# A change to a kernel

A Trainium2 kernel in raw Bass. Each change is traced through the code before it is run; then its result is given, and at the end why.

## The inputs

From the reference program:

~~~python
D_MODEL = 1024
BATCH = 1
SEQ = 256
DEPTH = 2
MLA_HEADS = 8
MLA_NOPE = 64
MLA_ROPE = 32
MLA_QK = MLA_NOPE + MLA_ROPE
MLA_V = 64
MLA_Q_RANK = 384
MLA_KV_RANK = 256
ROPE_BASE = 10000.0
Q_BLOCK = 128
GLA_HEADS = 4
GLA_DK = 64
GLA_DV = 128
GLA_GATE_RANK = 16
GLA_TAU = 16.0
GLA_CHUNK = 64
S5_CH = 512
S5_GROUP = 16
S5_GROUPS = S5_CH // S5_GROUP
S5_STATE = 64
S5_DT_MIN = 0.001
S5_DT_MAX = 0.1
N_BRANCH = 3
BRANCH_W = 512
D_FF = 4 * D_MODEL
EPS = 1e-6
IN_SIZES = (MLA_Q_RANK, MLA_KV_RANK, MLA_ROPE,
            GLA_HEADS * GLA_DK, GLA_HEADS * GLA_DK, GLA_HEADS * GLA_DV, GLA_GATE_RANK, GLA_HEADS * GLA_DV,
            S5_CH,
            N_BRANCH * D_MODEL)
D_IN = sum(IN_SIZES)
DEPTH_2 = 1
HEAD_DIM = 64
HEADS_PER_GROUP = 8
DILATED_GROUPS = ((128, 1), (512, 4), (2048, 16))
N_GROUPS = len(DILATED_GROUPS)
N_ATTN_HEADS = N_GROUPS * HEADS_PER_GROUP
ATTN_W = N_ATTN_HEADS * HEAD_DIM
ATTN_OUT_W = HEADS_PER_GROUP * HEAD_DIM
BLOCK = 128
RMS_EPS = 1e-6
def setup_inputs(seed=0):
    out = dict(first_inputs(seed))
    for name, value in second_inputs(seed + 1).items():
        if name != "x":
            out[name + "_2"] = value
    return out
def setup_inputs(seed=0):
    import zlib
    import numpy as np
    out = dict(_drawn_inputs(seed))
    spreads = {}
    factors = {'mla_q_norm_g': 8.0,
     'mla_kv_norm_g': 8.0,
     'mla_q_head_g': 8.0,
     'mla_k_head_g': 8.0,
     'gla_b_gate': 2.752,
     'gla_out_g': 5.876,
     's5_lam_re': 64.0,
     's5_b_re': 3.423,
     's5_b_im': 3.375,
     's5_c_re': 3.444,
     's5_c_im': 3.448,
     's5_b_glu': 48.772,
     'gate_b': 8.0,
     'rel_bias_table_2': 8.005,
     'b_glu_2': 18.075,
     'b_dw_2': 9.731,
     'b_conv_ln_2': 18.719,
     'b_conv_out_2': 12.407,
     'g_post_ffn_2': 8.524,
     'g_pre_mix_2': 6.216,
     'g_conv_ln_2': 6.663,
     'g_post_mix_2': 7.252}
    for name, (base, spread) in spreads.items():
        noise = np.random.default_rng([zlib.crc32(name.encode()), seed]).standard_normal(out[name].shape)
        drawn = base * np.exp(spread * noise) if base else spread * noise
        out[name] = __import__('jax').numpy.asarray(drawn.astype(out[name].dtype))
    for name, factor in factors.items():
        out[name] = (out[name] * factor).astype(out[name].dtype)
    return out
~~~

## The kernel

This version passes the check below. Parts that the changes do not touch are left out, as marked.

~~~python
import numpy as np
P = 128
T = 256
NT = T // P
DM = 1024
KD = DM // P
DEPTH = 2
HEADS, NOPE, ROPE, VD = 8, 64, 32, 64
QK = NOPE + ROPE
QR, KVR = 384, 256
GH, GDK, GDV, GRANK, CHUNK = 4, 64, 128, 16, 64
S5C, S5G, S5I, S5N = 512, 32, 16, 64
SJ = S5G * S5N // P
# ... lines 14 to 26 left out
Z_TILES = 19
# ... lines 28 to 32 left out
ROWS = {}
def _rows():
    at = 0
# ... lines 36 to 39 left out
        ROWS[name] = (at, n)
# ... lines 41 to 43 left out
def shape_constants():
    f = np.float32
    parts, where, at = [], {}, 0
# ... lines 47 to 109 left out
def build(nc, A, consts_dram, oneh_dram, where, out_dram, scratch):
# ... lines 111 to 118 left out
    NS = len(SLABS)
    I_Z, I_GV, I_GATE, I_UQ, I_GLU, I_UKV = 0, 19, 23, 39, 43, 45
    I_BRC, I_BRB, I_BRA, I_OUT, I_FF = 47, 55, 63, 67, 75
# ... lines 122 to 130 left out
    with ctx:
        def sb(name, shape, dt=f32, c=ctx):
            return c.enter_context(nc.sbuf_tensor(name, shape, dt))
        def sem(name):
            return ctx.enter_context(nc.semaphore(name))
# ... lines 136 to 140 left out
        sq = sb("sq", [P, KD, T])
# ... lines 142 to 151 left out
        rows = sb("rows", [P, P])
        cols = sb("cols", [P, P])
        def C(name, p0=0, p1=P):
            at, n = where[name]
            return cst[p0:p1, at:at + n]
        first = ExitStack()
        Z = sb("Z", [P, Z_TILES + 1, T], c=first)
        gv = sb("gv", [P, NT, BR], c=first)
        G = sb("G", [P, 3 * KD, T], c=first)
        AR = sb("AR", [P, 8192], c=first)
        WK = sb("WK", [P, 4608], c=first)
        o_hi = sb("o_hi", [P, 5, T], f32r, c=first)
        o_lo = sb("o_lo", [P, 5, T], f32r, c=first)
        dtr = sb("dtr", [SJ, 2 + P], c=first)
# ... lines 166 to 173 left out
        wg = Z[0:GRANK, Z_TILES, :]
# ... lines 175 to 177 left out
        Vt = AR[:, 4096:5120].rearrange("p (b n) -> p b n", b=NT)
# ... lines 179 to 197 left out
        ps = ctx.enter_context(nc.psum_tensor("ps", [P, 8 * 512], f32))
        def bank(i):
            return ps[:, 512 * i:512 * i + 512]
        def pair(i):
            return bank(i).rearrange("p (a t) -> p a t", a=2)
        PG = [bank(i) for i in range(PG_BANKS)]
        PY = bank(3)
        PA = [bank(4 + i) for i in range(4)]
# ... lines 206 to 209 left out
        used = sig("used", NS, 1)
# ... lines 211 to 215 left out
        vec_in = sig("vec_in", 16 * (len(ROWS) + 2))
# ... lines 217 to 221 left out
        sq_ok = sig("sq_ok", 2)
        ss_ok = sig("ss_ok", 2)
# ... lines 224 to 226 left out
        hl_ok = sig("hl_ok", 3)
# ... lines 228 to 244 left out
        pt_ok = sig("pt_ok", 8)
        pv_ps = sig("pv_ps", 4)
        gates_t = sig("gates_t", 2)
        oh_pair = sig("oh_pair", 4)
        ol_pair = sig("ol_pair", 4)
# ... lines 250 to 283 left out
        x_end = sig("x_end", 1, 1)
# ... lines 285 to 289 left out
        def col(name, i=0, p0=0, p1=P):
            at = ROWS[name][0] + i
# ... lines 292 to 297 left out
        L = DEPTH
        J_GLU, J_Q, J_K, J_V, J_GATE, J_AO, J_CO, J_MO, J_FF = 0, 16, 28, 40, 52, 68, 72, 80, 88
        V_GLU, V_Q, V_K, V_V, V_GATE, V_FF = 0, 8, 14, 20, 26, 34
        NC2 = FFN2 // 256
        second = ExitStack()
        q2 = sb("q2", [P, 12, T], c=second)
        k2 = sb("k2", [P, 12, T], c=second)
        v2 = sb("v2", [P, NT, ATTN_W], c=second)
# ... lines 306 to 309 left out
        o2_hi = sb("o2_hi", [P, 4, T], f32r, c=second)
        o2_lo = sb("o2_lo", [P, 4, T], f32r, c=second)
        Sb = [sb(f"Sb{i}", [P, 768], c=second) for i in range(2)]
        PT2 = [sb(f"PT2{i}", [P, 768], c=second) for i in range(2)]
# ... lines 314 to 317 left out
        oneh = PT2[0][0:99, 0:384]
        tabl = PT2[0][0:99, 384:408]
        brow = PT2[1][0:24, 0:384]
        wdw = q2[0:CONVW, 0:4, :].rearrange("p a t -> p (a t)")
# ... lines 322 to 324 left out
        tab_in = sig("tab_in", 0)
        vec2_in = sig("vec2_in", 0)
        brow_ps = sig("brow_ps", 0)
        brow_ok = sig("brow_ok", 0)
        brow_out = sig("brow_out", 0)
        bb_in = sig("bb_in", 0)
        cols2_ps = sig("cols2_ps", 0)
# ... lines 332 to 334 left out
        s2_rd = sig("s2_rd", 0)
# ... lines 336 to 339 left out
        pt2_ok = sig("pt2_ok", 0)
        pv2_ps = sig("pv2_ps", 0)
        o2h_ok = sig("o2h_ok", 0)
        o2l_ok = sig("o2l_ok", 0)
# ... lines 344 to 364 left out
        def col2(name, i=0):
            at = ROWS2[name][0] + i
            return cols[:, at:at + 1]
# ... lines 368 to 370 left out
        def up2_at(c):
            return J_FF if c == 0 else J_FF + 6 * c - 2
        def down2_at(c):
# ... lines 374 to 397 stand in the diff
                    band = bass.AP(scratch.tensor, 0, [[1, P], [384, 24], [1, 2 * P]])
                    sp.dma_start(BB[:, :, :], band).then_inc(bb_in.s, 16)
            sp.wait_ge(fin_ok.s, 1)
            sp.dma_start(out_dram[0].rearrange("(b p) n -> p b n", p=P), out_v).then_inc(stored.s, 16)
            sp.wait_ge(stored.s, 16)
        def pool_second(pool):
            for i in range(N2):
                _, _, kt, _, n = SL2[i]
                pool.wait_ge(hi_done.s, hi_done(L, i + 1))
                pool.wait_ge(used.s, used(L, max(i - RING + 1, 0)))
                nc.gpsimd.tensor_tensor(out=w_lo[i % RING][:, 0:kt * n], in0=raw[i % RING][:, 0:kt * n],
                                        in1=w_hi[i % RING][:, 0:kt * n], op=ALU.subtract).then_inc(lo_done.s, 1)
        def act_second(act):
# ... lines 411 to 417 left out
            def prep(upto):
                while ready[0] < min(upto, N2):
                    i = ready[0]
                    _, _, kt, _, n = SL2[i]
                    act.wait_ge(loaded[i % RING].s, loaded[i % RING](L, 16 * (i // RING + 1)))
                    act.wait_ge(used.s, used(L, max(i - RING + 1, 0)))
                    A_(w_hi[i % RING][:, 0:kt * n], raw[i % RING][:, 0:kt * n], ACT.Copy).then_inc(hi_done.s, 1)
                    ready[0] += 1
            def evacuate(u, last, writes):
                prep(last + RING)
                act.wait_ge(used.s, used(L, last + 1))
# ... lines 429 to 436 left out
            def pre_norm(k, slab):
                A_(sq[:, :, :], xT[:, :, :], ACT.Square).then_inc(sq_ok.s, 1)
                prep(slab)
                act.wait_ge(ss_ok.s, ss_ok(L, k))
                rms(PA[0][:, 0:T], DM, rs[:, 0:T]).then_inc(rs_ok.s, 1)
                act.wait_ge(hf_ok.s, hf_ok(L, 1 if k == 1 else 4))
                A_(h_hi[:, :, :], sq[:, :, :], ACT.Copy).then_inc(hh_ok.s, 1)
            def post_norm(k):
                A_(sq[:, :, :], PAall.rearrange("p (a t) -> p a t", t=T), ACT.Square).then_inc(post_sq.s, 1)
                act.wait_ge(post_ss.s, k)
                rms(PY[:, 0:T], DM, rs[:, 0:T]).then_inc(post_rs.s, 1)
            act.wait_ge(x_end.s, x_end(L, 0))
            pre_norm(1, 2)
            act.wait_ge(cols2_ok.s, 1)
            for j in range(KD):
                b = pair((V_GLU + j) % 3)
                if j >= 2:
                    act.wait_ge(glu_ok.s, j - 1)
                evacuate(V_GLU + j, J_GLU + 2 * j + 1, [
# ... lines 456 to 458 left out
            for r, (V0, J0, dst) in enumerate(((V_Q, J_Q, q2), (V_K, J_K, k2))):
                for u in range(6):
                    src = PG[(V0 + u) % 3].rearrange("p (n c) -> p n c", c=P)
                    d = dst[:, 2 * u:2 * u + 2, :].rearrange("p a t -> p (a t)").rearrange("p (n c) -> p n c", c=P)
                    evacuate(V0 + u, J0 + 2 * u + 1, [(d, src if r else reverse(src), ACT.Copy, {})])
            for u in range(6):
                evacuate(V_V + u, J_V + 2 * u + 1,
                         [(v2[:, :, 256 * u:256 * u + 256], pair((V_V + u) % 3), ACT.Copy, {})])
            def gate(u):
                evacuate(V_GATE + u, J_GATE + 2 * u + 1,
                         [(G2[:, 2 * u:2 * u + 2, :], pair((V_GATE + u) % 3), ACT.Tanh, dict(scale=0.5))])
            def exps(n):
                w = 3 * P * (n % 2 + 1)
# ... lines 472 to 490 stand in the diff
            act.wait_ge(xc_ok.s, 1)
            A_(sq[:, :, :], CA[:, :, :], ACT.Square).then_inc(lsq_ok.s, 1)
            act.wait_ge(ln_ps.s, 1)
            rms(PY[:, 0:T], DM, rs[:, 0:T], "eps_ln").then_inc(ln_rs.s, 1)
# ... lines 495 to 501 left out
            act.wait_ge(hf_ok.s, hf_ok(L, 2))
            A_(h_hi[:, :, :], CA[:, :, :], ACT.Copy, scale=0.5).then_inc(hh_ok.s, 1)
            prep(J_MO + 2)
            act.wait_ge(hf_ok.s, hf_ok(L, 3))
            A_(h_hi[:, :, :], G2[:, 0:KD, :], ACT.Copy, scale=0.5).then_inc(hh_ok.s, 1)
            prep(J_FF + 2)
            act.wait_ge(used.s, used(L, J_MO + KD))
            post_norm(1)
            act.wait_ge(post_ok.s, 1)
            pre_norm(2, J_FF + 2)
            for c in range(NC2):
# ... lines 513 to 516 left out
                if c == 0:
                    act.wait_ge(o2l_ok.s, 4)
# ... lines 519 to 522 left out
            act.wait_ge(used.s, used(L, N2))
            post_norm(2)
        def dve_second(dve):
# ... lines 526 to 531 left out
            def tt(out, a, b, op):
                return V.tensor_tensor(out=out, in0=a, in1=b, op=op)
            def stt(out, a, s, b, op0, op1):
                return V.scalar_tensor_tensor(out=out, in0=a, scalar=s, in1=b, op0=op0, op1=op1)
            def pre_norm(k, gain):
                dve.wait_ge(rs_ok.s, rs_ok(L, k))
                for j in range(KD):
                    ins = stt(sq[:, j, :], xT[:, j, :], col2(gain, j), rs[:, 0:T], ALU.mult, ALU.mult)
                ins.then_inc(hf_ok.s, 1)
                f = 1 if k == 1 else 4
                dve.wait_ge(hh_ok.s, hh_ok(L, f))
                tt(h_lo[:, :, :], sq[:, :, :], h_hi[:, :, :], ALU.subtract).then_inc(hl_ok.s, 1)
                dve.wait_ge(hl_ok.s, hl_ok(L, f))
            def post_norm(k, gain):
                dve.wait_ge(post_rs.s, k)
                for j in range(KD):
                    ins = stt(sq[:, j, :], PAall[:, T * j:T * j + T], col2(gain, j), rs[:, 0:T], ALU.mult, ALU.mult)
# ... lines 549 to 556 stand in the diff
            link(V.tensor_scalar(nb2[:, 0:8], cols[:, a:a + 8], 0.5, None, ALU.mult))
# ... lines 558 to 566 stand in the diff
                stt(Up[:, j, CONVW - 1:], fr[:, j % 2, 1, :], 1.0, fr[:, j % 2, 0, :], ALU.add, ALU.mult)\
                    .then_inc(glu_ok.s, 1)
            dve.wait_ge(glu_ok.s, KD)
            for j in range(KD):
# ... lines 571 to 576 left out
                ins = V.tensor_scalar(CA[:, j, :], CA[:, j, :], 0.5, col2("b_dw", j), ALU.mult, ALU.add)
            ins.then_inc(conv_ok.s, 1)
            def maxima(n):
                b = n % 2
# ... lines 581 to 587 stand in the diff
                dve.wait_ge(s2_rd.s, n + 1)
                link(V.tensor_reduce(st2[:, b:b + 1], Sb[b][:, 0:3 * w], AX.X, ALU.max))
                V.tensor_scalar(st2[:, 2 + n:3 + n], st2[:, b:b + 1], -1.0, None, ALU.mult).then_inc(mx2_ok.s, 1)
            def normalise(n):
                w = 3 * P * (n % 2 + 1)
                dve.wait_ge(p2_ex.s, n + 1)
# ... lines 594 to 599 stand in the diff
                if n + 1 < 16:
                    if n >= 1:
# ... lines 602 to 612 stand in the diff
            dve.wait_ge(xc_ok.s, 1)
            dve.wait_ge(ln_rs.s, 1)
            for j in range(KD):
                ins = stt(CA[:, j, :], CA[:, j, :], col2("g_conv_ln", j), rs[:, 0:T], ALU.mult, ALU.mult)
# ... lines 617 to 619 left out
            dve.wait_ge(hh_ok.s, hh_ok(L, 2))
            stt(h_lo[:, :, :], CA[:, :, :], 0.5, h_hi[:, :, :], ALU.mult, ALU.subtract).then_inc(hl_ok.s, 1)
            dve.wait_ge(used.s, used(L, J_AO + 4))
# ... lines 623 to 626 left out
            dve.wait_ge(used.s, used(L, J_CO + KD))
# ... lines 628 to 633 left out
            dve.wait_ge(hh_ok.s, hh_ok(L, 3))
            stt(h_lo[:, :, :], g, 0.5, h_hi[:, :, :], ALU.mult, ALU.subtract).then_inc(hl_ok.s, 1)
            dve.wait_ge(hl_ok.s, hl_ok(L, 3))
            post_norm(1, "g_post_mix")
            pre_norm(2, "g_pre_ffn")
            for c in range(NC2):
                th, gt, up_ = ffb[c % 2]
                dve.wait_ge(evac.s, evac(L, V_FF + 2 * c + 2))
                if c >= 2:
                    dve.wait_ge(used.s, used(L, down2_at(c - 2) + 2))
# ... lines 644 to 646 left out
                stt(f_lo[c % 2][:, :, :], gt, 0.5, f_hi[c % 2][:, :, :], ALU.mult, ALU.subtract).then_inc(ff2_ok.s, 1)
# ... lines 648 to 650 left out
        def pe_second(pe):
            MM = nc.tensor.matmul
            ones = C("ones")
            def split_mm(out, w, x, first_k, last_k, skip=False):
                MM(out, w[0], x[0], start=first_k, stop=False, skip_group_check=skip)
                MM(out, w[0], x[1], start=False, stop=False, skip_group_check=skip)
                return MM(out, w[1], x[0], start=False, stop=last_k, skip_group_check=skip)
            def weights(i):
                pe.wait_ge(lo_done.s, lo_done(L, i + 1))
                return slab2(i, w_hi), slab2(i, w_lo)
            def free(u):
                pe.wait_ge(evac.s, evac(L, max(u - PG_BANKS + 1, 0)))
# ... lines 663 to 669 left out
            def sums(x, n, out):
                for j in range(n):
                    last = MM(out, ones, x[:, j, :], start=j == 0, stop=j == n - 1)
                return last
            def tiles(J0, V0, lo, hi):
                for t in range(lo, hi):
                    u = V0 + t // 2
# ... lines 677 to 695 stand in the diff
                u = V_V + t // 2
                wh, wl = weights(J_V + t)
                if t % 2 == 0:
                    free(u)
                for b in range(NT):
                    out = pair(u % 3)[:, b, P * (t % 2):P * (t % 2) + P]
# ... lines 702 to 704 left out
                                        k == 0, k == KD - 1)
                last.then_inc(used.s, 1)
            def scores(n):
# ... lines 708 to 744 stand in the diff
            pe.wait_ge(o2l_ok.s, 4)
            for s in range(4):
                for m in range(2):
                    last = product(J_AO + s, pair(4 + s)[:, m, :], P * m, o2_hi, o2_lo)
                last.then_inc(used.s, 1)
            pe.wait_ge(conv_ok.s, 1)
            sums(CA, KD, PY[:, 0:T]).then_inc(mu_ps.s, 1)
            pe.wait_ge(lsq_ok.s, 1)
            sums(sq, KD, PY[:, 0:T]).then_inc(ln_ps.s, 1)
            pe.wait_ge(hl_ok.s, hl_ok(L, 2))
            pe.wait_ge(ao_ok.s, 1)
            for m in range(KD):
                product(J_CO + m, PAall[:, T * m:T * m + T], 0, h_hi, h_lo).then_inc(used.s, 1)
            pe.wait_ge(hl_ok.s, hl_ok(L, 3))
            for m in range(KD):
                product(J_MO + m, PAall[:, T * m:T * m + T], 0, h_hi, h_lo).then_inc(used.s, 1)
            pe.wait_ge(post_sq.s, 1)
            sums(sq, KD, PY[:, 0:T]).then_inc(post_ss.s, 1)
            pe.wait_ge(sq_ok.s, sq_ok(L, 2))
            sums(sq, KD, PA[0][:, 0:T]).then_inc(ss_ok.s, 1)
            pe.wait_ge(hl_ok.s, hl_ok(L, 4))
            def up(c):
                for s in range(2):
                    u = V_FF + 2 * c + s
                    free(u)
                    for m in range(2):
                        product(up2_at(c) + 2 * s + m, pair(u % 3)[:, m, :], 0, h_hi, h_lo).then_inc(used.s, 1)
            up(0)
            for c in range(NC2):
# ... lines 774 to 776 left out
                if c == 0:
                    pe.wait_ge(rs_ok.s, rs_ok(L, 2))
                for k in range(2):
# ... lines 780 to 785 left out
                    last.then_inc(used.s, 1)
            pe.wait_ge(post_sq.s, 2)
            sums(sq, KD, PY[:, 0:T]).then_inc(post_ss.s, 1)
            pe.wait_ge(post_ok.s, 2)
            for b in range(NT):
                for j in range(KD):
                    last = nc.tensor.transpose(PAall[:, DM * b + P * j:DM * b + P * j + P],
                                               xT[:, j, P * b:P * b + P], C("ident"))
            last.then_inc(fin_ps.s, 1)
        def y_take(dve, l, g, stt):
            dve.wait_ge(y_ps.s, y_ps(l, g + 1))
            stt(sq[:, g, :], Z[:, Z_SU + g, :], col("s5_d", g), PY[:, 0:T], ALU.mult, ALU.add)\
# ... lines 798 to 800 left out
        def _(sp):
            sp.wait_ge(rows_zero.s, 1)
            sp.dma_start(cst[:, :], consts_dram).then_inc(consts_in.s, 16)
            xv = sq[:, :, :].rearrange("p a t -> p (a t)").rearrange("p (b n) -> p b n", b=NT)
# ... lines 805 to 831 stand in the diff
                                sp.dma_start(Bn[64 * g:64 * g + 64, r, :, :], mat).then_inc(mat_in.s, 16)
                        for r, name in enumerate(("s5_c_re", "s5_c_im")):
                            mat = A[name][one].rearrange("o (q g) i n -> (o g i) q n", q=4)
                            sp.dma_start(Cn[:, r, :, :], mat).then_inc(mat_in.s, 16)
# ... lines 836 to 841 stand in the diff
            with pool.Fori(0, DEPTH) as l:
                for i in range(NS):
                    _, _, kt, _, n = SLABS[i]
                    pool.wait_ge(hi_done.s, hi_done(l, i + 1))
                    pool.wait_ge(used.s, used(l, max(i - RING + 1, 0)))
                    nc.gpsimd.tensor_tensor(out=w_lo[i % RING][:, 0:kt * n], in0=raw[i % RING][:, 0:kt * n],
                                            in1=w_hi[i % RING][:, 0:kt * n], op=ALU.subtract)\
# ... lines 849 to 851 left out
        def _(act):
# ... lines 853 to 860 left out
            with act.Fori(0, DEPTH) as l:
                step[0] = 0
                ready = [0]
                def prep(upto):
                    while ready[0] < min(upto, NS):
# ... lines 866 to 868 left out
                        act.wait_ge(used.s, used(l, max(i - RING + 1, 0)))
# ... lines 870 to 872 left out
                def evacuate(u, last, writes):
                    prep(last + RING)
                    act.wait_ge(used.s, used(l, last + 1))
# ... lines 876 to 882 left out
                def norm_part(k, slab):
                    A_(sq[:, :, :], xT[:, :, :], ACT.Square).then_inc(sq_ok.s, 1)
                    prep(slab)
                    act.wait_ge(ss_ok.s, ss_ok(l, k + 1))
                    rms(PA[0][:, 0:T], DM, rs[:, 0:T]).then_inc(rs_ok.s, 1)
                act.wait_ge(xt_ok.s, 1)
                act.wait_ge(x_end.s, x_end(l, 0))
                act.wait_ge(vec_in.s, vec_in(l, vec_in.per))
                A_(dtr[:, 0:2], dtr[:, 0:2], ACT.Exp).then_inc(dt_row.s, 1)
                norm_part(0, 2)
                act.wait_ge(hf_ok.s, hf_ok(l, 1))
                A_(h_hi[:, :, :], sq[:, :, :], ACT.Copy).then_inc(hh_ok.s, 1)
# ... lines 895 to 923 left out
                for r, dst in enumerate((BT, CT)):
                    act.wait_ge(bc_ps.s, bc_ps(l, r + 1))
                    src = ps[:, 2048 + 1024 * r:3072 + 1024 * r]
# ... lines 927 to 967 left out
                A_(e1[:, :, :], e1[:, :, :], ACT.Ln, bias=C("one")).then_inc(gg_ex.s, 1)
                prep(I_BRC)
                def head_rms(k, dst, U):
                    for b in range(4):
                        act.wait_ge(qk_ss.s, qk_ss(l, 4 * k + b + 1))
                        A_(dst[0:QK, 2 * b:2 * b + 2, :].rearrange("p h t -> p (h t)"), PG[(U + b) % 3][0:QK, :],
                           ACT.Ln, scale=1.0 / QK, bias=C("eps", 0, QK)).then_inc(evac.s, 1)
# ... lines 975 to 978 left out
                for s in range(2):
                    for i in range(2):
# ... lines 981 to 984 left out
                        act.wait_ge(used.s, used(l, I_UKV + s + 1))
# ... lines 986 to 1000 left out
                for i in range(4):
                    act.wait_ge(used.s, used(l, I_BRC + i + 1))
# ... lines 1003 to 1005 left out
                A_(keT.rearrange("p b a c -> p (b a c)"), PA[1], ACT.Copy).then_inc(keT_ok.s, 1)
                act.wait_ge(go_ps.s, go_ps(l, 1))
                A_(sq[:, 0:4, :].rearrange("p a t -> p (a t)"), ps[:, 3072:4096], ACT.Square).then_inc(gs_sq.s, 1)
# ... lines 1009 to 1012 left out
                link(A_(d, ps[:, 2048:3072], ACT.Ln, scale=1.0 / GDV, bias=C("eps")), l)
# ... lines 1014 to 1016 left out
                act.wait_ge(used.s, used(l, I_UKV + 2))
                act.wait_ge(of_ok.s, of_ok(l, 4))
                A_(o_hi[:, 0:4, :], sq[:, 0:4, :], ACT.Copy).then_inc(oh_ok.s, 1)
                prep(I_BRB + 2)
                gate(10)
                def exps(n):
                    pr, b = n // 2, n % 2
                    act.wait_ge(mx_ok.s, mx_ok(l, n + 1))
                    w = P * (b + 1)
                    for hh in range(2):
                        ins = A_(Pb[n % 2][:, hh * w:hh * w + w], PA[n % 2][:, hh * w:hh * w + w], ACT.Exp,
# ... lines 1028 to 1033 stand in the diff
                        exps(n + 1)
                    act.wait_ge(pt_ps.s, pt_ps(l, n + 1))
                    w = 2 * P * (n % 2 + 1)
# ... lines 1037 to 1047 stand in the diff
                act.preload_act_table_set("natural_log_exp_and_others")
                prep(I_OUT + 2)
                act.wait_ge(hf_ok.s, hf_ok(l, 2))
                A_(h_hi[:, :, :], G[:, 0:KD, :], ACT.Copy, scale=0.5).then_inc(hh_ok.s, 1)
                prep(I_OUT + RING)
                for i in range(KD):
                    if i < KD - 1:
                        act.wait_ge(used.s, used(l, I_OUT + i + 1))
# ... lines 1056 to 1059 left out
                A_(h_hi[:, :, :], sq[:, :, :], ACT.Copy).then_inc(hh_ok.s, 1)
                for c in range(NCH):
                    if c >= 2:
                        act.wait_ge(ff_sq.s, ff_sq(l, c - 1))
                    evacuate(U_FF + c, up_at(c) + 1,
                             [(fr[:, c % 2, :, :], pair((U_FF + c) % 3), ACT.Relu, {})])
# ... lines 1066 to 1069 left out
        def _(dve):
# ... lines 1071 to 1077 left out
            def tt(out, a, b, op):
                return V.tensor_tensor(out=out, in0=a, in1=b, op=op)
            def stt(out, a, s, b, op0, op1):
                return V.scalar_tensor_tensor(out=out, in0=a, scalar=s, in1=b, op0=op0, op1=op1)
            def split_lo(dst, src, src_hi):
                return tt(dst, src, src_hi, ALU.subtract)
            def norm_apply(l, k, gain, flag_k):
# ... lines 1085 to 1089 left out
                split_lo(h_lo[:, :, :], sq[:, :, :], h_hi[:, :, :]).then_inc(hl_ok.s, 1)
                dve.wait_ge(hl_ok.s, hl_ok(l, flag_k))
            V.memset(rows[:, :], 0.0).then_inc(rows_zero.s, 1)
# ... lines 1093 to 1098 left out
            with dve.Fori(0, DEPTH) as l:
# ... lines 1100 to 1167 left out
                for r, m in enumerate(("pair", "npair")):
                    for g in range(2):
                        at = where[m][0] + g
# ... lines 1171 to 1294 left out
                for n in (1, 2):
                    src = d1 if n == 1 else d0[:, 1, :, :]
# ... lines 1297 to 1318 left out
                split_lo(o_lo[:, 0:4, :], sq[:, 0:4, :], o_hi[:, 0:4, :]).then_inc(ol_ok.s, 1)
# ... lines 1320 to 1322 left out
                cosb = C("rope_cos", NOPE, QK).unsqueeze(1).to_broadcast([ROPE, HEADS, T])
                sinb = C("rope_sin", NOPE, QK).unsqueeze(1).to_broadcast([ROPE, HEADS, T])
# ... lines 1325 to 1328 left out
                def maxima(n):
# ... lines 1330 to 1332 left out
                    s2 = PA[n % 2][:, 0:2 * w].rearrange("p (h k) -> p h k", h=2)
                    diag = s2[:, :, w - P:w]
                    link(tt(diag, diag, C("causal").unsqueeze(1).to_broadcast([P, 2, P]), ALU.min))
# ... lines 1336 to 1338 left out
                def normalise(n):
                    w = P * (n % 2 + 1)
                    dve.wait_ge(p_ex.s, p_ex(l, n + 1))
                    link(V.reciprocal(st[:, 40 + 2 * (n % 2):42 + 2 * (n % 2)], st[:, 24 + 2 * n:26 + 2 * n]))
                    for hh in range(2):
                        v = Pb[n % 2][:, hh * w:hh * w + w]
# ... lines 1345 to 1358 stand in the diff
                stt(h_lo[:, :, :], G[:, 0:KD, :], 0.5, h_hi[:, :, :], ALU.mult, ALU.subtract).then_inc(hl_ok.s, 1)
                dve.wait_ge(used.s, used(l, I_OUT + KD))
                tt(xT[:, :, :], xT[:, :, :], PAall.rearrange("p (a t) -> p a t", t=T), ALU.add)\
# ... lines 1362 to 1364 left out
                for c in range(NCH):
                    f = fr[:, c % 2, :, :]
                    dve.wait_ge(evac.s, evac(l, U_FF + c + 1))
                    if c >= 2:
                        dve.wait_ge(used.s, used(l, down_at(c - 2) + 2))
                    link(tt(f, f, f, ALU.mult))
                    link(V.tensor_copy(f_hi[c % 2][:, :, :], f))
                    split_lo(f_lo[c % 2][:, :, :], f, f_hi[c % 2][:, :, :]).then_inc(ff_sq.s, 1)
                dve.wait_ge(used.s, used(l, NS))
                tt(xT[:, :, :], xT[:, :, :], PAall.rearrange("p (a t) -> p a t", t=T), ALU.add)\
                    .then_inc(x_end.s, 1)
                dve.wait_ge(x_end.s, x_end(l, 1))
# ... lines 1377 to 1379 left out
        def _(pe):
            MM = nc.tensor.matmul
            def split_mm(out, w, x, first_k, last_k, skip=False):
                a = MM(out, w[0], x[0], start=first_k, stop=False, skip_group_check=skip)
# ... lines 1384 to 1405 left out
            with pe.Fori(0, DEPTH) as l:
                ones = C("ones")
                def sums(x, n, out, p1=P):
                    for j in range(n):
                        last = MM(out, ones[0:p1, 0:p1], x[:, j, :], start=j == 0, stop=j == n - 1)
                    return last
                def gates(lo, hi):
                    for i in range(lo, hi):
# ... lines 1414 to 1417 left out
                        product(l, gate_slab(i), pair(u % 3)[:, i % 2, :], 0, P, h_hi, h_lo).then_inc(used.s, 1)
# ... lines 1419 to 1421 left out
                nc.tensor.transpose(PA[1][:, 0:N_ROWS], rows[0:N_ROWS, :], C("ident", 0, N_ROWS)[:, 0:N_ROWS])
                nc.tensor.transpose(PA[1][:, P:P + SJ], dtr[:, 2:2 + P], C("ident", 0, SJ)[:, 0:SJ])\
# ... lines 1424 to 1477 left out
                def drive(g):
                    if g:
                        pe.wait_ge(bu_rd.s, bu_rd(l, g))
                    for j in range(4):
                        rr_ = slice(32 * j, 32 * j + 32)
# ... lines 1483 to 1549 left out
                        last = nc.tensor.transpose(PA[1][:, c:c + P], e3[:, t, P * b:P * b + P], C("ident"))
# ... lines 1551 to 1554 left out
                for h in range(GH):
                    t, par = h // 2, h % 2
                    rr_ = slice(64 * par, 64 * par + 64)
# ... lines 1558 to 1562 left out
                for n in range(3):
                    rr_ = slice(64 * (n % 2), 64 * (n % 2) + 64)
# ... lines 1565 to 1573 left out
                for h in range(GH):
                    t, par = h // 2, h % 2
                    rr_ = slice(64 * par, 64 * par + 64)
# ... lines 1577 to 1600 left out
                def scores(n):
                    pr, b = n // 2, n % 2
                    w = P * (b + 1)
                    if n >= 2:
                        pe.wait_ge(p_ex.s, p_ex(l, n - 1))
                    for hh in range(2):
                        h = 2 * pr + hh
                        last = MM(PA[n % 2][:, hh * w:hh * w + w], q[0:QK, h, P * b:P * b + P], kk[0:QK, h, 0:w],
                                  start=True, stop=True)
                    last.then_inc(s_ps.s, 1)
                pe.wait_ge(qk_ok.s, qk_ok(l, 2))
                scores(0)
                scores(1)
                for n in range(8):
                    pr, b = n // 2, n % 2
# ... lines 1616 to 1619 left out
                    for hh in range(2):
                        for kb in range(b + 1):
                            c = P * (hh * (b + 1) + kb)
                            last = nc.tensor.transpose(PA[2 + n % 2][:, c:c + P],
                                                       Pb[n % 2][:, hh * w + P * kb:hh * w + P * kb + P], C("ident"))
                    last.then_inc(pt_ps.s, 1)
                    if n == 2:
                        gates(22, 24)
# ... lines 1628 to 1640 stand in the diff
                pe.wait_ge(ol_pair.s, ol_pair(l, 4))
                branch(I_BRA, o_hi, o_lo)
                pe.wait_ge(hl_ok.s, hl_ok(l, 2))
                for m in range(KD):
                    i = I_OUT + m
                    weights(l, i)
                    last = product(l, i, PAall[:, T * m:T * m + T], 0, P, h_hi, h_lo).then_inc(used.s, 1)
                pe.wait_ge(sq_ok.s, sq_ok(l, 2))
                sums(sq, KD, PA[0][:, 0:T]).then_inc(ss_ok.s, 1)
                pe.wait_ge(hl_ok.s, hl_ok(l, 3))
                def up(c):
                    for m in range(2):
# ... lines 1653 to 1656 left out
                        product(l, i, pair((U_FF + c) % 3)[:, m, :], 0, P, h_hi, h_lo).then_inc(used.s, 1)
                up(0)
                for c in range(NCH):
# ... lines 1660 to 1664 left out
                    for k in range(2):
# ... lines 1666 to 1672 left out
                        last.then_inc(used.s, 1)
# ... lines 1674 to 1676 left out
HD2, ATTN_W, CONVW, FFN2 = 64, 1536, 31, 2816
EPS_LN = 1e-5
ROWS2 = {}
def _rows2():
    at = 0
    for name, n in (("g_pre_mix", 8), ("b_glu", 16), ("b_dw", 8), ("g_conv_ln", 8), ("b_conv_ln", 8),
                    ("b_conv_out", 8), ("g_post_mix", 8), ("g_pre_ffn", 8), ("g_post_ffn", 8)):
        ROWS2[name] = (at, n)
        at += n
    return at
N_ROWS2 = _rows2()
# ... lines 1688 to 1724 left out
def kernel(**inputs):
# ... lines 1726 to 1732 left out
    arrays, A = {"shape_constants_dram": table}, {}
    consts = nc.dram_tensor("shape_constants_dram", table.shape, f32, kind="ExternalInput").ap()
    for name in _INS + _INS2:
        a = _np.ascontiguousarray(inputs[name])
        arrays[f"in_{name}_dram"] = a
        A[name] = nc.dram_tensor(f"in_{name}_dram", a.shape, _mybir.dt.from_np(a.dtype), kind="ExternalInput").ap()
    out = nc.dram_tensor("out_dram", (1, T, DM), f32, kind="ExternalOutput").ap()
    arrays["distance_table_dram"] = distance_table()
    oneh = nc.dram_tensor("distance_table_dram", (99, 408), f32, kind="ExternalInput").ap()
# ... lines 1742 to 1745 left out
~~~

## The check

Each version is built for the chip and then run in the instruction-level simulator with its race detector on. The run must end, and the outputs must be finite and agree with the reference within bounds. A version can fail by a data race, a semaphore race, a deadlock, NaN or inf, wrong values, a read of memory that it has not written, or a refusal by the build. The simulator fills memory that was never written with NaN and refuses most reads of bytes that still belong to an earlier tile.

## Change 1, to the kernel above

~~~diff
--- before.py
+++ after.py
@@ -374,24 +374,29 @@
             return J_FF + 6 * c + (8 if c < NC2 - 1 else 4)
         def reverse(a):
             return a[:, :, ::-1]
+        S_AT, PT_AT = (2048, 2560), 3328
+        def o2_ps(pr):
+            return reverse(pair(3)[:, pr % 2, :].rearrange("p (n c) -> p n c", c=P))
         def sp_second(sp):
-            sp.wait_ge(x_end.s, x_end(L, 0))
-            sp.dma_start(oneh, oneh_dram[:, 0:384]).then_inc(tab_in.s, 16)
-            sp.dma_start(tabl, oneh_dram[:, 384:408]).then_inc(tab_in.s, 16)
-            sp.wait_ge(tab_in.s, 32)
-            for g in range(3):
-                sp.dma_start(tabl[33 * g:33 * g + 32, 8 * g:8 * g + 8], A["rel_bias_table_2"][:, 8 * g:8 * g + 8])\
-                  .then_inc(tab_in.s, 16)
-            for name, (at, n) in ROWS2.items():
-                src = A[name + "_2"][0:1].rearrange("o (j p) -> (o j) p", p=P)
-                sp.dma_start(rows[at:at + n, :], src).then_inc(vec2_in.s, 16)
-            sp.dma_start(wdw, A["w_dw_2"][0]).then_inc(vec2_in.s, 16)
             for i in range(N2):
                 w, r0, kt, c0, n = SL2[i]
                 sp.wait_ge(lo_done.s, lo_done(L, max(i - RING + 1, 0)))
                 src = A[w + "_2"][0, r0:r0 + kt * P, c0:c0 + n].rearrange("(k p) n -> p k n", p=P)
                 sp.dma_start(slab2(i, raw), src).then_inc(loaded[i % RING].s, 16)
-                if i == 8:
+                if i == 1:
+                    for name, (at, n_) in ROWS2.items():
+                        src = A[name + "_2"][0:1].rearrange("o (j p) -> (o j) p", p=P)
+                        sp.dma_start(rows[at:at + n_, :], src).then_inc(vec2_in.s, 16)
+                if i == 2:
+                    sp.wait_ge(x_end.s, x_end(L, 0))
+                    sp.dma_start(oneh, oneh_dram[:, 0:384]).then_inc(tab_in.s, 16)
+                    sp.dma_start(tabl, oneh_dram[:, 384:408]).then_inc(tab_in.s, 16)
+                    sp.wait_ge(tab_in.s, 32)
+                    for g in range(3):
+                        sp.dma_start(tabl[33 * g:33 * g + 32, 8 * g:8 * g + 8],
+                                     A["rel_bias_table_2"][:, 8 * g:8 * g + 8]).then_inc(tab_in.s, 16)
+                    sp.dma_start(wdw, A["w_dw_2"][0]).then_inc(tab_in.s, 16)
+                if i == 10:
                     sp.wait_ge(brow_ok.s, 1)
                     sp.dma_start(scratch, brow).then_inc(brow_out.s, 16)
                     sp.wait_ge(brow_out.s, 16)
@@ -472,19 +477,21 @@
                 act.wait_ge(mx2_ok.s, n + 1)
                 A_(Sb[n % 2][:, 0:w], Sb[n % 2][:, 0:w], ACT.Exp, bias=st2[:, 2 + n:3 + n],
                    accum_out=st2[:, 20 + n:21 + n]).then_inc(p2_ex.s, 1)
+            def take_pair(pr):
+                act.wait_ge(pv2_ps.s, pr + 1)
+                A_(o2_hi[:, pr, :].rearrange("p (n c) -> p n c", c=P), o2_ps(pr), ACT.Copy).then_inc(o2h_ok.s, 1)
             exps(0)
             for n in range(16):
                 w = 3 * P * (n % 2 + 1)
                 if n + 1 < 16:
                     exps(n + 1)
                 act.wait_ge(pt2_ps.s, n + 1)
-                A_(PT2[n % 2][:, 0:w], ps[:, 3072:3072 + w], ACT.Copy).then_inc(pt2_ok.s, 1)
-                if n % 2 == 0:
+                A_(PT2[n % 2][:, 0:w], ps[:, PT_AT:PT_AT + w], ACT.Copy).then_inc(pt2_ok.s, 1)
+                if n % 2 == 1:
                     gate(n // 2)
-                if n % 4 == 3:
-                    act.wait_ge(pv2_ps.s, n // 4 + 1)
-                    A_(o2_hi[:, n // 4, :].rearrange("p (n c) -> p n c", c=P),
-                       reverse(PY[:, 0:T].rearrange("p (n c) -> p n c", c=P)), ACT.Copy).then_inc(o2h_ok.s, 1)
+                if n % 4 == 0 and n:
+                    take_pair(n // 4 - 1)
+            take_pair(3)
             prep(J_AO + 4)
             act.wait_ge(mu_ps.s, 1)
             A_(rs[:, T:2 * T], PY[:, 0:T], ACT.Copy, scale=1.0 / DM).then_inc(mu_ok.s, 1)
@@ -549,8 +556,6 @@
                 link(ins)
                 tt(xT[:, :, :], xT[:, :, :], sq[:, :, :], ALU.add).then_inc(post_ok.s, 1)
                 dve.wait_ge(post_ok.s, k)
-            dve.wait_ge(brow_ps.s, 1)
-            V.tensor_copy(brow, PA[1][0:24, 0:384]).then_inc(brow_ok.s, 1)
             dve.wait_ge(cols2_ps.s, 1)
             link(V.tensor_copy(cols[:, 0:N_ROWS2], PA[2][:, 0:N_ROWS2]))
             a = ROWS2["b_glu"][0] + KD
@@ -558,9 +563,12 @@
             a = ROWS2["b_conv_ln"][0]
             V.tensor_scalar(nb2[:, 8:16], cols[:, a:a + 8], 0.5, None, ALU.mult).then_inc(cols2_ok.s, 1)
             dve.wait_ge(cols2_ok.s, 1)
+            pre_norm(1, "g_pre_mix")
+            dve.wait_ge(brow_ps.s, 1)
+            V.tensor_copy(brow, PA[1][0:24, 0:384]).then_inc(brow_ok.s, 1)
+            dve.wait_ge(cols2_ps.s, 2)
             V.tensor_copy(wc[:, :, :].rearrange("p j k -> p (j k)"), PA[3][:, 0:KD * CONVW]).then_inc(cols2_ok.s, 1)
             dve.wait_ge(cols2_ok.s, 2)
-            pre_norm(1, "g_pre_mix")
             link(V.memset(Up[:, :, 0:CONVW - 1], 0.0))
             for j in range(KD):
                 dve.wait_ge(evac.s, evac(L, V_GLU + j + 1))
@@ -581,7 +589,7 @@
                 w = P * (b + 1)
                 h = n // 2
                 dve.wait_ge(s2_ps.s, n + 1)
-                S3 = ps[:, 2048:2048 + 3 * w].rearrange("p (g k) -> p g k", g=3)
+                S3 = ps[:, S_AT[b]:S_AT[b] + 3 * w].rearrange("p (g k) -> p g k", g=3)
                 bias = BB[:, :, :].rearrange("p (g h) k -> p h g k", g=3)[:, h, :, 2 * P - w:2 * P]
                 dst = Sb[b][:, 0:3 * w].rearrange("p (g k) -> p g k", g=3)
                 stt(dst, S3, 0.125, bias, ALU.mult, ALU.add).then_inc(s2_rd.s, 1)
@@ -594,6 +602,10 @@
                 link(V.reciprocal(st2[:, 40 + n:41 + n], st2[:, 20 + n:21 + n]))
                 V.tensor_scalar(Sb[n % 2][:, 0:w], Sb[n % 2][:, 0:w], st2[:, 40 + n:41 + n], None, ALU.mult)\
                     .then_inc(p2_ok.s, 1)
+            def pair_lo(pr):
+                dve.wait_ge(o2h_ok.s, pr + 1)
+                o3 = [x[:, pr, :].rearrange("p (n c) -> p n c", c=P) for x in (o2_lo, o2_hi)]
+                tt(o3[0], o2_ps(pr), o3[1], ALU.subtract).then_inc(o2l_ok.s, 1)
             dve.wait_ge(bb_in.s, 16)
             maxima(0)
             for n in range(16):
@@ -602,11 +614,9 @@
                         dve.wait_ge(pt2_ps.s, n)
                     maxima(n + 1)
                 normalise(n)
-                if n % 4 == 3:
-                    dve.wait_ge(o2h_ok.s, n // 4 + 1)
-                    o3 = [x[:, n // 4, :].rearrange("p (n c) -> p n c", c=P) for x in (o2_lo, o2_hi)]
-                    tt(o3[0], reverse(PY[:, 0:T].rearrange("p (n c) -> p n c", c=P)), o3[1], ALU.subtract)\
-                        .then_inc(o2l_ok.s, 1)
+                if n % 4 == 0 and n:
+                    pair_lo(n // 4 - 1)
+            pair_lo(3)
             dve.wait_ge(mu_ok.s, 1)
             tt(CA[:, :, :], CA[:, :, :], rs[:, T:2 * T].unsqueeze(1).to_broadcast([P, KD, T]), ALU.subtract)\
                 .then_inc(xc_ok.s, 1)
@@ -677,19 +687,21 @@
                     if t % 2 == 0:
                         free(u)
                     product(J0 + t, pair(u % 3)[:, t % 2, :], 0, h_hi, h_lo).then_inc(used.s, 1)
-            pe.wait_ge(tab_in.s, 16 * 5)
             pe.wait_ge(x_end.s, x_end(L, 0))
+            pe.wait_ge(vec2_in.s, 16 * len(ROWS2))
+            nc.tensor.transpose(PA[2][:, 0:N_ROWS2], rows[0:N_ROWS2, :], C("ident", 0, N_ROWS2)[:, 0:N_ROWS2])\
+                .then_inc(cols2_ps.s, 1)
+            pe.wait_ge(sq_ok.s, sq_ok(L, 1))
+            sums(sq, KD, PA[0][:, 0:T]).then_inc(ss_ok.s, 1)
+            pe.wait_ge(hl_ok.s, hl_ok(L, 1))
+            tiles(J_GLU, V_GLU, 0, 4)
+            pe.wait_ge(tab_in.s, 16 * 6)
             MM(PA[1][0:24, 0:384], tabl, oneh, start=True, stop=True).then_inc(brow_ps.s, 1)
-            pe.wait_ge(vec2_in.s, 16 * (len(ROWS2) + 1))
-            nc.tensor.transpose(PA[2][:, 0:N_ROWS2], rows[0:N_ROWS2, :], C("ident", 0, N_ROWS2)[:, 0:N_ROWS2])
             for j in range(KD):
                 last = nc.tensor.transpose(PA[3][:, CONVW * j:CONVW * j + CONVW], wdw[:, P * j:P * j + P],
                                            C("ident", 0, CONVW)[:, 0:CONVW])
             last.then_inc(cols2_ps.s, 1)
-            pe.wait_ge(sq_ok.s, sq_ok(L, 1))
-            sums(sq, KD, PA[0][:, 0:T]).then_inc(ss_ok.s, 1)
-            pe.wait_ge(hl_ok.s, hl_ok(L, 1))
-            tiles(J_GLU, V_GLU, 0, 16)
+            tiles(J_GLU, V_GLU, 4, 16)
             tiles(J_Q, V_Q, 0, 12)
             tiles(J_K, V_K, 0, 12)
             for t in range(12):
@@ -708,37 +720,38 @@
                 h, b = n // 2, n % 2
                 w = P * (b + 1)
                 rr_ = slice(64 * (h % 2), 64 * (h % 2) + 64)
-                if n:
-                    pe.wait_ge(s2_rd.s, n)
+                if n >= 2:
+                    pe.wait_ge(s2_rd.s, n - 1)
                 for g in range(3):
                     t = (8 * g + h) // 2
-                    last = MM(ps[:, 2048 + w * g:2048 + w * g + w], q2[rr_, t, P * b:P * b + P], k2[rr_, t, 0:w],
+                    at = S_AT[b] + w * g
+                    last = MM(ps[:, at:at + w], q2[rr_, t, P * b:P * b + P], k2[rr_, t, 0:w],
                               start=True, stop=True)
                 last.then_inc(s2_ps.s, 1)
             pe.wait_ge(evac.s, evac(L, V_V + 6))
             scores(0)
+            scores(1)
             for n in range(16):
                 h, b = n // 2, n % 2
                 w = P * (b + 1)
-                if n + 1 < 16:
-                    scores(n + 1)
                 pe.wait_ge(p2_ok.s, n + 1)
                 if n:
                     pe.wait_ge(pt2_ok.s, n)
                 for i in range(3 * (b + 1)):
-                    last = nc.tensor.transpose(ps[:, 3072 + P * i:3072 + P * i + P], Sb[b][:, P * i:P * i + P],
+                    last = nc.tensor.transpose(ps[:, PT_AT + P * i:PT_AT + P * i + P], Sb[b][:, P * i:P * i + P],
                                                C("ident"))
                 last.then_inc(pt2_ps.s, 1)
-                if b == 0:
-                    tiles(J_GATE, V_GATE, n, n + 2)
+                if n + 2 < 16:
+                    scores(n + 2)
+                tiles(J_GATE, V_GATE, n, n + 1)
                 pe.wait_ge(pt2_ok.s, n + 1)
-                if n % 4 == 0 and n:
-                    pe.wait_ge(o2l_ok.s, n // 4)
+                if n % 4 == 0 and n >= 8:
+                    pe.wait_ge(o2l_ok.s, n // 4 - 1)
                 m = 3 * (b + 1)
                 for i in range(m):
                     g, kb = i // (b + 1), i % (b + 1)
                     c = HD2 * (8 * g + h)
-                    last = MM(PY[64 * (h % 2):64 * (h % 2) + 64, P * b:P * b + P], v2[:, kb, c:c + HD2],
+                    last = MM(pair(3)[64 * (h % 2):64 * (h % 2) + 64, h // 2 % 2, P * b:P * b + P], v2[:, kb, c:c + HD2],
                               PT2[b][:, P * i:P * i + P], start=i == 0, stop=i == m - 1)
                 if n % 4 == 3:
                     last.then_inc(pv2_ps.s, 1)
@@ -805,27 +818,27 @@
             sp.dma_start(xv, A["x"][0].rearrange("(b p) n -> p b n", p=P)).then_inc(x_in.s, 16)
             with sp.Fori(0, DEPTH) as l:
                 one = bass.ds(l, 1)
-                for n_, (name, (at, n)) in enumerate(ROWS.items()):
-                    src = A[name][one]
-                    if name.startswith("s5_lam"):
-                        src = src.rearrange("o (j g) n -> (o j) (g n)", g=2)
-                    elif name == "s5_d":
-                        src = src.rearrange("o (q g) i -> (o q) (g i)", q=4)
-                    elif "head_g" in name:
-                        pass
-                    else:
-                        src = src.rearrange("o (j p) -> (o j) p", p=P)
-                    if n_ == 0:
-                        sp.wait_ge(x_end.s, x_end(l, 0))
-                    sp.dma_start(rows[at:at + n, 0:src.shape[1]], src).then_inc(vec_in.s, 16)
-                sp.dma_start(dtr[:, 0:2], A["s5_log_dt"][one].rearrange("o (j g) -> (o j) g", g=2))\
-                  .then_inc(vec_in.s, 16)
-                sp.dma_start(wg, A["gla_w_gate"][one].rearrange("o r n -> (o r) n")).then_inc(vec_in.s, 16)
+                def vectors():
+                    for name, (at, n) in ROWS.items():
+                        src = A[name][one]
+                        if name.startswith("s5_lam"):
+                            src = src.rearrange("o (j g) n -> (o j) (g n)", g=2)
+                        elif name == "s5_d":
+                            src = src.rearrange("o (q g) i -> (o q) (g i)", q=4)
+                        elif "head_g" in name:
+                            pass
+                        else:
+                            src = src.rearrange("o (j p) -> (o j) p", p=P)
+                        sp.dma_start(rows[at:at + n, 0:src.shape[1]], src).then_inc(vec_in.s, 16)
+                    sp.dma_start(dtr[:, 0:2], A["s5_log_dt"][one].rearrange("o (j g) -> (o j) g", g=2))\
+                      .then_inc(vec_in.s, 16)
+                    sp.dma_start(wg, A["gla_w_gate"][one].rearrange("o r n -> (o r) n")).then_inc(vec_in.s, 16)
                 def load(i):
                     w, r0, kt, c0, n = SLABS[i]
                     src = A[w][one, r0:r0 + kt * P, c0:c0 + n].rearrange("o (k p) n -> (o p) k n", p=P)
                     sp.wait_ge(lo_done.s, lo_done(l, max(i - RING + 1, 0)))
                     if i == 4:
+                        sp.wait_ge(x_end.s, x_end(l, 0))
                         for r, name in enumerate(("s5_b_re", "s5_b_im")):
                             for g in range(2):
                                 mat = A[name][one].rearrange("o (j g) n i -> (o g) n j i", g=2)[g]
@@ -836,6 +849,8 @@
                     sp.dma_start(slab_w(i, raw), src).then_inc(loaded[i % RING].s, 16)
                 for i in range(NS):
                     load(i)
+                    if i == 1:
+                        vectors()
             sp_second(sp)
         @block.gpsimd
         def _(pool):
@@ -1028,6 +1043,9 @@
                                  bias=st[:, 8 + 2 * n + hh:9 + 2 * n + hh], scale=QK ** -0.5,
                                  accum_out=st[:, 24 + 2 * n + hh:25 + 2 * n + hh])
                     ins.then_inc(p_ex.s, 1)
+                def take_pair(pr):
+                    act.wait_ge(pv_ps.s, pv_ps(l, pr + 1))
+                    A_(o_hi[:, pr, :], pair(3)[:, pr % 2, :], ACT.Copy).then_inc(oh_pair.s, 1)
                 exps(0)
                 for n in range(8):
                     if n + 1 < 8:
@@ -1037,11 +1055,11 @@
                     A_(PTs[n % 2][:, 0:w], PA[2 + n % 2][:, 0:w], ACT.Copy).then_inc(pt_ok.s, 1)
                     if n == 2:
                         gate(11)
-                    if n % 2:
-                        act.wait_ge(pv_ps.s, pv_ps(l, n // 2 + 1))
+                    if n == 0:
                         act.wait_ge(used.s, used(l, I_BRB + 4))
-                        ins = A_(o_hi[:, n // 2, :], PY[:, 0:T], ACT.Copy)
-                        ins.then_inc(oh_pair.s, 1)
+                    elif n % 2 == 0:
+                        take_pair(n // 2 - 1)
+                take_pair(3)
                 prep(I_BRA + RING)
                 act.wait_ge(evac.s, evac(l, U_GATE0 + 4))
                 A_(G[:, 0:KD, :], G[:, 0:KD, :], ACT.Tanh, scale=0.5).then_inc(gates_t.s, 1)
@@ -1345,14 +1363,17 @@
                         c = 40 + 2 * (n % 2) + hh
                         ins = V.tensor_scalar(v, v, st[:, c:c + 1], None, ALU.mult)
                     ins.then_inc(p_ok.s, 1)
+                def pair_lo(pr):
+                    dve.wait_ge(oh_pair.s, oh_pair(l, pr + 1))
+                    split_lo(o_lo[:, pr, :], pair(3)[:, pr % 2, :], o_hi[:, pr, :]).then_inc(ol_pair.s, 1)
                 maxima(0)
                 for n in range(8):
                     if n + 1 < 8:
                         maxima(n + 1)
                     normalise(n)
-                    if n % 2:
-                        dve.wait_ge(oh_pair.s, oh_pair(l, n // 2 + 1))
-                        split_lo(o_lo[:, n // 2, :], PY[:, 0:T], o_hi[:, n // 2, :]).then_inc(ol_pair.s, 1)
+                    if n % 2 == 0 and n:
+                        pair_lo(n // 2 - 1)
+                pair_lo(3)
                 dve.wait_ge(gates_t.s, gates_t(l, 2))
                 merge(0)
                 dve.wait_ge(hh_ok.s, hh_ok(l, 2))
@@ -1628,13 +1649,13 @@
                     if n + 2 < 8:
                         scores(n + 2)
                     pe.wait_ge(pt_ok.s, pt_ok(l, n + 1))
-                    if b == 0 and n:
-                        pe.wait_ge(ol_pair.s, ol_pair(l, pr))
+                    if b == 0 and pr >= 2:
+                        pe.wait_ge(ol_pair.s, ol_pair(l, pr - 1))
                     for hh in range(2):
                         h = 2 * pr + hh
                         for kb in range(b + 1):
                             c = P * (hh * (b + 1) + kb)
-                            last = MM(PY[64 * hh:64 * hh + 64, P * b:P * b + P], Vt[:, kb, VD * h:VD * h + VD],
+                            last = MM(pair(3)[64 * hh:64 * hh + 64, pr % 2, P * b:P * b + P], Vt[:, kb, VD * h:VD * h + VD],
                                       PTs[n % 2][:, c:c + P], start=kb == 0, stop=kb == b)
                     if b:
                         last.then_inc(pv_ps.s, 1)
~~~

### Trace

1. Hunks in order.
- a: adds `S_AT = (2048, 2560)`, `PT_AT = 3328`, `o2_ps` (half of bank 3). In `sp_second`, `rows` loads move to i==1 without the `x_end` wait, tables and `wdw` to i==2 on `tab_in`, the band to i==10.
- b: `act_second`: `take_pair` reads a bank 3 half one step later; PT copy from `PT_AT`; `gate` on odd n.
- c, d: `dve_second`: the `brow` and `wc` copies move after `pre_norm`; new wait `cols2_ps` 2.
- e, f, g: score read from `S_AT[b]`; `pair_lo` reads a bank 3 half one step later.
- h: PE start of the second stage reordered; `tab_in` 96, `vec2_in` 144.
- i: scores run two ahead; transposes go to `PT_AT`; PV goes to `pair(3)` half `h // 2 % 2`; the `o2l_ok` wait is loosened.
- j, k: layer vector loads move to i==1; the `x_end` wait moves to i==4.
- l, m: first-stage ACT `take_pair`, bank 3 half `pr % 2`.
- n: first-stage DVE `pair_lo`.
- o: first-stage PV into half `pr % 2`; the `ol_pair` wait applies only for `pr >= 2`, at `pr - 1`.

2. Bank 3 geometry. `pair(3)` is `ps[:, 1536:2048]` split in two: half 0 is columns 1536..1791, half 1 is 1792..2047. Both lie in one 2 KiB bank. The PV matmuls write partitions 0..63 and 64..127, so all four quadrants; the readers `pair(3)[:, pr % 2, :]` cover all 128 partitions. The Trainium skill, "PSUM — Partial Sum Buffer", states that two engines on one bank and quadrant collide even at disjoint columns, and that guards must go by bank, not by address.

3. First stage, ScalarE against TensorE (hunks l, m, o). ACT order: PT copy n=0, n=1, n=2 (`pt_ok` = 3), `gate(11)`, then `take_pair(0)`, which waits `pv_ps` ≥ 1 (raised by PV n=1) and reads half 0. PE at n=2 (pr=1, b=0): `pe.wait_ge(pt_ok.s, pt_ok(l, n + 1))` is `pt_ok` ≥ 3, and the `ol_pair` wait is skipped because `pr >= 2` is false. PE then writes half 1. Does anything order `take_pair(0)` against that write?
- Read before write: the last ACT signal PE waits on is `pt_ok` 3, raised by an instruction ahead of `take_pair(0)`. No.
- Write before read: ACT waits `pv_ps` 1 only. `gate(11)` waits on `used` for `gates(22, 24)`, which PE issues before the PV of n=2. No.
The ScalarE read of bank 3 and the TensorE write of bank 3 at n=2 are unordered, and both are released at about the same point.

4. First stage, VectorE against TensorE (hunk n). DVE at n=2: `maxima(3)`, `normalise(2)`, `pair_lo(0)`, which waits `oh_pair` ≥ 1 and reads half 0. PE's PV n=2 needs `pt_ok` 3, which rests on `normalise(2)`, issued before `pair_lo(0)`. So PV n=2 is also unordered against this read. PV n=3 follows `normalise(3)`, issued after `pair_lo(0)`, but no printed wait is on `ol_pair` 1 until n=4. Middle trip n=4 (pr=2): PE waits `ol_pair` ≥ 1, which protects the bytes of half 0, then writes half 0 while `take_pair(1)` and `pair_lo(1)` read half 1. The same conflict appears. At n=6: wait `ol_pair` ≥ 2, write half 1, readers on half 0. Last: `take_pair(3)` waits `pv_ps` 4, and `pe.wait_ge(ol_pair.s, ol_pair(l, 4))` holds PE back. The bytes are protected on each trip; the bank is not at n=2, 4, 6.

5. Written-bits in bank 3. Each group starts with `start=kb == 0` and ends before the next begins; clearing leaves the other half's data readable. Values are not harmed by this.

6. Counts in the first stage. `oh_pair` and `ol_pair` get takes at n=2, 4, 6 plus the final one, 4 per layer, equal to `sig("oh_pair", 4)`. `take_pair(0)` needs only PV n=1, which needs `pt_ok` 2, already raised, so no cycle forms. The `used(l, I_BRB + 4)` wait now sits at n==0, ahead of every `take_pair` write of `o_hi`; where PE issues that branch is left out.

7. Vector loads (hunks j, k). In layer 1, `vectors()` follows `load(1)`, whose wait is `lo_done(l, max(i - RING + 1, 0))`, meaning all of layer 0's slabs are split if the helper counts by layer. The removed wait was `x_end(l, 0)`. Are layer 0's reads of `rows`, `dtr`, `wg` finished? The `rows` transpose is at the top of PE's layer. Pool's last split waits `used(l, max(i - RING + 1, 0))`, raised by later matmuls, and matmuls complete in program order per the Trainium skill, "TensorE: Matmul & The Clock Gate". That closes PE's reads. ACT and DVE accesses to `dtr`, and the reader of `wg`, are partly left out. For layer 0, `sp.wait_ge(rows_zero.s, 1)` still precedes the loads. The `vec_in` total is unchanged.

8. `sp_second` (hunk a). `rows` at i==1 follows the same chain as step 7. `vec2_in`: 9 names × 16 = 144, matching `16 * len(ROWS2)`. `tab_in`: 2 + 3 + 1 DMAs = 96, matching `16 * 6`; the inner wait at 32 comes with only two DMAs issued. PE reaches `tab_in` after `tiles(J_GLU, V_GLU, 0, 4)`, which needs slabs 0..3; SP's `x_end` wait at i==2 does not depend on them. SP at i==10 waits `brow_ok`, which needs `brow_ps`, raised after tile 3, so no cycle is visible.

9. Second-stage start (hunks c, d, h). `cols2_ps` is now raised twice by PE, and DVE waits 1 then 2. ACT's `cols2_ok` ≥ 1 still means `nb2` is written. The DVE copy of PA[1] can run while PE writes PA[3] and then banks 0..2, the copy of PA[3] while PE writes banks 0..2: different banks. `wdw` in `q2` is read by transposes before `tiles(J_Q…)`, whose `used` gates the ACT writes of `q2`.

10. Second-stage attention banks (hunks b, e, i). Scores b=0: 2048..2431, bank 4. Scores b=1: 2560..3327, bank 5 and the lower half of bank 6 (3072..3327); each 256-wide matmul stays in one bank. Transposes: 3328..4095, upper half of bank 6 and bank 7. PE at n=0 transposes into bank 6 after `p2_ok` ≥ 1; DVE's `maxima(1)` reads bank 6 earlier and its `s2_rd` wait precedes `normalise(0)`, so that pair is ordered. At n=1, PE raises `pt2_ps` 2, then `scores(3)` writes 3072..3327 for g=2 after `s2_rd` ≥ 2 only, while ACT, released by `pt2_ps` 2, copies 3328..4095. Bank 6 is touched by both with nothing between them.

11. Second-stage bank 3 (hunks b, f, g, i). At n=4 PE writes half 1 with no `o2l_ok` wait (`n >= 8` false), while `take_pair(0)` and `pair_lo(0)` read half 0, as in step 3. `gate(n // 2)` on odd n needs tiles n−1 and n, issued before PE's `pt2_ok` n+1 wait; that holds without a cycle.

12. Weighing. No new operand is illegal, the counts agree, and no cycle or unwritten read shows in the printed lines. The missing order on bank 3 exists on every schedule: first in layer 0 at n=2 (steps 3, 4), then at n=4, 6, then banks 6 and 3 in the second stage. This is raw Bass, so only the written waits order these accesses. The accesses touch disjoint columns, so a detector that judged by bytes alone would let them through. The forecast is a PSUM bank conflict on bank 3 in the first attention loop.

Verdict before the run: it fails with a data race (chance of passing: 12 in 100).

### Result

The version failed with a data race.

~~~text
PsumBankConflict: PSUM bank conflict (core 0): Activation READ(ps) and the earlier PE WRITE(ps) both use PSUM bank 3, partitions 0-31, and nothing orders them: the earlier instruction is PE instruction #1805 and engine Activation is only synchronized with PE instructions through #1802.
Prior Instruction I-9155 :  PE Matmult wait:S[pt_ok]>=R[PE_tmp_9088] out=[dt.float32@ps_set+1792:[[4096, 64], [1, 128]]] in=[dt.float32@AR_set+6144:[[8192, 128], [1, 128]], dt.float32@AR_set+4224:[[8192, 128], [1, 64]]] start_tensor_calc=True stop_tensor_calc=True tile_size=(128, 64) tile_position=(0, 0) 
Current Instruction I-3411 : ACT Activation wait:S[pv_ps]>=R[Activation_tmp_2958] out=[dt.float32r@o_hi_set:[[1280, 128], [1, 256]]] in=[dt.float32@ps_set+1536:[[4096, 128], [1, 256]], 0, 1, 0] func=ActivationFunctionType.Copy  update:S[oh_pair]++1
~~~

## Trying a fix

Step 3 found it: ACT I-3411 is `take_pair(0)` reading `ps_set+1536`, PE I-9155 (#1805) the n=2 PV at `ps_set+1792`, both bank 3. PE needs `ol_pair` per pair before its next PV; steps 11 and 10 show the same slip at `o2l_ok` and bank 6's `pt2_ok`.

~~~diff
--- before.py
+++ after.py
@@ -723,4 +723,6 @@
                 if n >= 2:
                     pe.wait_ge(s2_rd.s, n - 1)
+                    if b:
+                        pe.wait_ge(pt2_ok.s, n - 1)
                 for g in range(3):
                     t = (8 * g + h) // 2
@@ -746,6 +748,6 @@
                 tiles(J_GATE, V_GATE, n, n + 1)
                 pe.wait_ge(pt2_ok.s, n + 1)
-                if n % 4 == 0 and n >= 8:
-                    pe.wait_ge(o2l_ok.s, n // 4 - 1)
+                if n % 4 == 0 and n:
+                    pe.wait_ge(o2l_ok.s, n // 4)
                 m = 3 * (b + 1)
                 for i in range(m):
@@ -1650,6 +1652,6 @@
                         scores(n + 2)
                     pe.wait_ge(pt_ok.s, pt_ok(l, n + 1))
-                    if b == 0 and pr >= 2:
-                        pe.wait_ge(ol_pair.s, ol_pair(l, pr - 1))
+                    if b == 0 and n:
+                        pe.wait_ge(ol_pair.s, ol_pair(l, pr))
                     for hh in range(2):
                         h = 2 * pr + hh
~~~

Each new pair in bank 3 now follows both reads of the old one, and odd scores follow the ScalarE copy out of bank 6. The takes need only earlier PV matmuls and transposes already issued, so no cycle forms, and no count changes. The remaining risk lies in the moved loads of `rows`, `dtr` and `wg`, whose order rests partly on left-out lines, and in the second stage, which the first message hid. Chance of passing: 77 in 100.

The patched version passed the check.

The run confirms that the three waits together pass; none was tried alone, and the patched version was not run on a chip. They cure the fault. The `ol_pair` and `o2l_ok` waits are again the lines from before the change, so the halves of bank 3 no longer let PV run ahead of the takes, while the other moves of the change stay; `pt2_ok` also holds g=0 and 1, though g=2 alone reaches bank 6. "The takes need only earlier PV matmuls and transposes" omits what ScalarE must pass before a take, such as the scores behind its `exps`, and in the first stage `gate(11)`, which needs `gates(22, 24)`. PE issues those before the waits too.

## Why change 1 failed

The rule is from the Trainium skill, "PSUM — Partial Sum Buffer": two engines on one bank and quadrant need ordering, even at disjoint columns. Before the change, `if b == 0 and n: pe.wait_ge(ol_pair.s, ol_pair(l, pr))` held each new pair's PV behind both reads of the last pair. On a chip, that page says, an overlap in time raises `PSUM_COLLISION` and corrupts reads (not run).

The trace in hindsight. The forecast was right. Step 3 decided it, naming the pair that the message reports, on the geometry of step 2. Step 12's doubt about a detector judging by bytes is settled: the message judges by bank and partitions. The faults of steps 4, 10 and 11 were not run to a report; the patched version adds the order that each of them found missing. Steps 6, 7 and 8 rested partly on left-out lines or on an assumed count of `lo_done`; the patched version keeps those vector loads and counts, and its run reported nothing against them.

To carry over. When a change double-buffers a PSUM result and loosens the writer's wait, compute the bank of each half: two halves of one 2 KiB bank on the same quadrants still need the reader ordered against the next matmul.
